# A change to a kernel

A Trainium2 kernel in Tile. Each change is traced through the code before it is run; then its result is given, and at the end why.

## The inputs

From the reference program:

~~~python
D_MODEL = 1024
BATCH = 1
SEQ = 256
DEPTH = 2
CHUNK = 64
Q_BLOCK = 128
SSD_HEADS = 8
SSD_HEAD_DIM = 64
SSD_WIDTH = SSD_HEADS * SSD_HEAD_DIM
SSD_GROUPS = 2
SSD_STATE = 128
SSD_CONV = 4
SSD_CHUNK = CHUNK
DIFF_HEADS = 4
DIFF_HEAD_DIM = 64
DIFF_V_DIM = 2 * DIFF_HEAD_DIM
DIFF_WIDTH = DIFF_HEADS * DIFF_V_DIM
ROT_DIM = DIFF_HEAD_DIM // 4
ROPE_THETA = 500000.0
MIX_WIDTH = SSD_WIDTH + DIFF_WIDTH
CONV_CH = SSD_WIDTH + 2 * SSD_GROUPS * SSD_STATE
QK_WIDTH = DIFF_HEADS * 2 * DIFF_HEAD_DIM
IN_SPLITS = (SSD_WIDTH, SSD_WIDTH + CONV_CH, SSD_WIDTH + CONV_CH + SSD_HEADS,
             SSD_WIDTH + CONV_CH + SSD_HEADS + QK_WIDTH,
             SSD_WIDTH + CONV_CH + SSD_HEADS + 2 * QK_WIDTH)
IN_COLS = SSD_WIDTH + CONV_CH + SSD_HEADS + 2 * QK_WIDTH + DIFF_WIDTH
D_FF = 2816
FFN_RES_WEIGHT = 0.5
DEEPNORM_ALPHA = (2 * DEPTH) ** 0.25
DEEPNORM_BETA = (8 * DEPTH) ** -0.25
N_SUB = 3
LN_EPS = 1e-5
~~~

The reference program's inputs, by name, type and shape:

~~~text
x: float32 [1, 256, 1024]
c: float32 [1, 1024]
positions: int32 [1, 256]
w_ada: float32 [2, 1024, 9216]
b_ada: float32 [2, 9216]
w_ffn_in: float32 [2, 2, 1024, 5632]
w_ffn_out: float32 [2, 2, 2816, 1024]
w_in: float32 [2, 1024, 3080]
conv_w: float32 [2, 4, 1024]
conv_b: float32 [2, 1024]
dt_bias: float32 [2, 8]
a_log: float32 [2, 8]
d_skip: float32 [2, 8]
ssd_norm_w: float32 [2, 512]
diff_lambda: float32 [2, 4, 64]
subln_w: float32 [2, 128]
w_out: float32 [2, 1024, 1024]
ln_g: float32 [2, 3, 1024]
ln_b: float32 [2, 3, 1024]
~~~

## The kernel

This version passes the check below. Parts that the changes do not touch are left out, as marked.

~~~python
import math
from contextlib import ExitStack
import numpy as np
import concourse.bass as bass
import concourse.tile as tile
from concourse import mybir
from concourse.masks import make_identity
from concourse._compat import with_exitstack
F32 = mybir.dt.float32
F32R = mybir.dt.float32r
BF16 = mybir.dt.bfloat16
I32 = mybir.dt.int32
AF = mybir.ActivationFunctionType
ALU = mybir.AluOpType
AX = mybir.AxisListType
PSUM = bass.MemoryType.PSUM
P = 128
D = 1024
KT = D // P
SEQ = 256
T = SEQ // P
DEPTH = 2
DFF = 2816
BC = 256
NB = DFF // BC
N_SUB = 3
ALPHA = (2 * DEPTH) ** 0.25
EPS = 1e-5
HEADS = 8
HD = 64
CHUNK = 64
ROPE_THETA = 500000.0
Z0, X0, DT0, Q0, K0, V0 = 0, 512, 1536, 1544, 2056, 2568
NA = 2
NDEF = 4
NW = 26
NRAW = 9
XAT = 2
AHEAD = 9
HIFIRST = 1
PRE = 2
MIX_ADA = (4, 0)
FFN_TO_MIX = ("d0,l,h,d1,d2,d3,0 mean,0 rstd,h,h,0 squares,h,l,0 rstd2,h,h,h,0 turn,1 gate,1 gate,0 us,0 u,1 mean,0,"
              "1 rstd,l,h,1 squares,s2,S0,L0,1 rstd2,l,L1,1 turn,S1,e,L3,1,U3,T3").split(",")
MIX_TO_FFN = ("l,d0,h,h,d1,d2,d3,0 mean,h,0 rstd,0 squares,l,0 rstd2,0 turn,1 gate,1 gate,h,0 us,0 u,1 mean,h,0,1 rstd,"
              "l,1 squares,T2,1 rstd2,U2,S0,L0,l,L1,1 turn,S1,L2,e,L3,U3,h,T3,1").split(",")
FFN_TO_FFN = ("h,l,d0,0 mean,d1,0 rstd,h,h,d2,d3,0 squares,l,0 rstd2,h,l,0 turn,h,1 gate,1 gate,0 us,0 u,1 mean,h,0,"
              "1 rstd,l,1 squares,s2,S0,L0,1 rstd2,l,L1,1 turn,S1,e,L3,T3,U3,h,1").split(",")
ORDERS = {"x": FFN_TO_MIX, "m": MIX_TO_FFN, "f": FFN_TO_FFN}
MIX = ("st 1,qk 0 1,ev 1 0,rope 0 0,st 1,small,ev 0 1,tqk 0 0,qk 1 1,rope 1 0,ev 1 1,st 1,st 1,st 1,st 2,st 1,"
       "tqk 1 0,dt,dtf,rope 0 1,xm 2,xm 3,st 1,tqk 0 1,rope 1 1,st 1,st 1,st 1,st 1,xe 2,st 1,sc 0,cums,tqk 1 1,"
       "sm 0,sc 1,xe 3,st 2,sm 1,xm 0,xe 0,cb 0,gram,st 1,st 1,xm 1,am 0,v 0,st 2,xe 1,ta 0,seg 0,sg 0,tx 1,vc 0,"
       "st 1,tx 0,am 1,cb 1,seg 1,st 1,v 1,vc 1,ta 1,st 1,av 0,y 0,st 1,sg 1,z 0,carry,gz 0,av 1,z 1,st 1,up z1,"
       "up w2,st 1,st 1,tf 0 1,y 1,st 2,st 1,st 1,flush,tf 0 0,rows,p 0 1,up w1,up w3,gz 1,flush,up w0,p 0 0,"
       "tf 1 1,tf 1 0,p 1 1,p 1 0,pre").split(",")
HEAD = ("b,n0,r0,a,n1,x0,a,a,a,c0,r1,x1,a,a,a,p0,a,p1,h,m,h,h,l,l,h,l,h,l,U00,a,U01,a,L00,L01,a,a,c0,U10,a,a,U11,"
        "a,h,a,p0,L10,p1,L11,+,h,m,k,h,h,h,l,l,U00,l,U01,l,h,l,L00,L01,e00,h,U10,e10,l,h,l,U11,t00,h,l,L10,t10,l,"
        "L11,h,l,e01,t01,h,l,e11,h,l,t11").split(",")
@with_exitstack
def kernel_body(
# ... lines 61 to 82 left out
):
    nc = tc.nc
    G = nc.gpsimd
    class Queue:
        strict = False
        def __init__(self, engine):
            self.engine, self.last, self.after = engine, None, None
        def __getattr__(self, op):
            emit = getattr(self.engine, op)
            def run(*args, **kwargs):
                ins = emit(*args, **kwargs)
                if self.strict:
                    tc.keep_in_program_order(ins)
                    self.last = ins.ins.name
                return ins
            return run
    V, S, PE = Queue(nc.vector), Queue(nc.scalar), Queue(nc.tensor)
    def in_order(on, pe=False):
        V.strict = S.strict = on
        PE.strict = on and pe
    def load(out, src):
        tc.keep_in_program_order(nc.sync.dma_start(out, src))
    cp = ctx.enter_context(tc.tile_pool(name="cp", bufs=1))
    wp = ctx.enter_context(tc.tile_pool(name="wp", bufs=NW))
    rp = ctx.enter_context(tc.tile_pool(name="rp", bufs=NRAW))
    hp = ctx.enter_context(tc.tile_pool(name="hp", bufs=NDEF + 1))
    tp = ctx.enter_context(tc.tile_pool(name="tp", bufs=2))
    sm = ctx.enter_context(tc.tile_pool(name="sm", bufs=3))
    pacc = ctx.enter_context(tc.tile_pool(name="pacc", bufs=4, space=PSUM))
    pgu = ctx.enter_context(tc.tile_pool(name="pgu", bufs=2, space=PSUM))
    pms = ctx.enter_context(tc.tile_pool(name="pms", bufs=2, space=PSUM))
    def wtile(shape, name, dt=F32):
        return wp.tile([P] + list(shape), dt, tag="w", name=name)
    def mps(name):
        return pms.tile([P, 512], F32, tag="ms", name=name)
    def gps(name):
        return pgu.tile([P, 512], F32, tag="gu", name=name)
    def aps(name):
        return [apt(f"{name}_{h}") for h in range(2)]
    def apt(name):
        return pacc.tile([P, 512], F32, tag="acc", name=name)
    def f(ap):
        return ap.bitcast(F32)
    def mm3(o, lh, ll, rh, rl, first, last):
        PE.matmul(o, lhsT=lh, rhs=rh, start=first, stop=False)
        PE.matmul(o, lhsT=lh, rhs=rl, start=False, stop=False)
        PE.matmul(o, lhsT=ll, rhs=rh, start=False, stop=last)
    def split(src, hi, lo):
        S.copy(hi, src)
        V.tensor_tensor(lo, src, f(hi), op=ALU.subtract)
    ident = cp.tile([P, P], F32, name="ident")
    make_identity(nc, ident)
    ones = cp.tile([P, P], F32, name="ones")
    G.memset(ones, 1.0)
    tri = cp.tile([P, P], F32, name="tri")
    G.affine_select(out=tri, in_=ones, compare_op=ALU.is_ge, fill=0.0, base=0,
                    pattern=[[1, P]], channel_multiplier=-1)
    gtm = cp.tile([P, P], F32, name="gtm")
    G.affine_select(out=gtm, in_=ones, compare_op=ALU.is_gt, fill=0.0, base=0,
                    pattern=[[-1, P]], channel_multiplier=1)
    neghalf = cp.tile([P, 16], F32, name="neghalf")
    G.memset(neghalf, -0.5)
    xs = cp.tile([P, T, D], F32, name="xs")
    uH = cp.tile([P, T, KT, P], F32R, name="uH")
    uL = cp.tile([P, T, KT, P], F32R, name="uL")
    def rstd(ms, n, name):
        r = sm.tile([P, 16], F32, tag="rs", name=name)
        G.tensor_tensor(r[:, :n], ms, neghalf[:, :n], op=ALU.pow)
        return r
    items = []
    pos = {"load": 0, "hi": 0, "lo": 0}
    raws, tiles, done = {}, {}, {}
    late = []
    def plan(kind, key, src):
        done[kind, key] = 2 * len(items) + 2
        items.append((kind, key, src))
    def issue_loads(upto):
        while pos["load"] < min(upto, 2 * len(items)):
            n = pos["load"]
            i, h = divmod(n, 2)
            kind, key, src = items[i]
            if kind == "pair":
                half = src[h].rearrange("(k p) c -> p k c", p=P)
            else:
                half = src.rearrange("(h k p) c -> h p k c", h=2, p=P)[h]
            shape = {"cols": [4, BC], "pair": [4, BC], "adh": [2, 512]}.get(kind, [1, D])
            raw = rp.tile([P] + shape, F32, tag="raw", name=f"raw_{key}_{h}")
            nc.sync.dma_start(raw, half)
            raws[n] = raw[:, 0, :] if shape[0] == 1 else raw
            pos["load"] += 1
    sel4 = cp.tile([P, 4], F32, name="sel4")
    G.affine_select(out=sel4, in_=ones[:, 0:4], compare_op=ALU.is_equal, fill=0.0, base=0,
                    pattern=[[-32, 4]], channel_multiplier=1)
    sel1 = cp.tile([P, 1], F32, name="sel_all")
    V.tensor_reduce(sel1, sel4, axis=AX.X, op=ALU.add)
    ADA = ("ada", "adh")
    def hi_step():
        n = pos["hi"]
        i, h = divmod(n, 2)
        kind, key, _ = items[i]
        if kind in ADA:
            return False
        issue_loads(n + 1)
        shape = [D] if kind == "rows" else [4, BC]
        ht, lt = [wtile(shape, f"{e}{key}_{h}", F32R) for e in "hl"]
        tiles.setdefault((kind, key), []).append((ht, lt))
        keep(S.copy(ht, raws[n]), "a")
        pos["hi"] += 1
        return True
    def hi(n):
        for _ in range(n):
            if pos["hi"] >= 2 * len(items) or pos["hi"] >= pos["load"] or not hi_step():
                return
    def step(n=1):
        for _ in range(n):
            k = pos["lo"]
            if k >= 2 * len(items):
                return
            i, h = divmod(k, 2)
            kind, key, _ = items[i]
            issue_loads(k + 1)
            if kind in ADA:
                pos["hi"] = max(pos["hi"], k + 1)
                {"ada": ada_step, "adh": adh_step}[kind](key, raws.pop(k), h)
            else:
                if pos["hi"] <= k:
                    hi_step()
                ht, lt = tiles[kind, key][h]
                keep(V.tensor_tensor(lt, raws.pop(k), f(ht), op=ALU.subtract), "v")
            pos["lo"] += 1
            issue_loads(k + 1 + AHEAD)
    stream = {}
    def order(ins, name):
        tc.add_manual_dep(ins.ins, name, mybir.DependencyInfo(
            mybir.DependencyClass.NoSync, mybir.DependencyReason.SCHED_ONLY), reason="order of issue")
    def keep(ins, e):
        stream[e] = ins.ins.name
        q = V if e == "v" else S
        if q.last and not q.strict:
            order(ins, q.last)
    def upto(kind, key):
        step(done[kind, key] - pos["lo"])
    def take(kind, key):
        upto(kind, key)
        return tiles.pop((kind, key))
    def flush():
        while late:
            late.pop(0)()
    cT = cp.tile([P, KT], F32, name="cT")
    cw = cp.tile([P, KT, 32], F32, name="cw")
    brs, bcol = [], []
    def setup_cond():
        crow = tp.tile([KT, P], F32, tag="row8", name="crow", bufs=1)
        nc.sync.dma_start(crow, c_in.rearrange("o (k p) -> (o k) p", p=P))
        nc.sync.dma_start(xs[:, 0, :], x_in[0, 0:P, :])
        for l in range(DEPTH):
            br = tp.tile([72, P], F32, tag=f"brow{l}", name=f"br{l}", bufs=1)
# ... lines 240 to 243 left out
        issue_loads(AHEAD)
        pc = mps("pc")
        PE.transpose(pc[:, :KT], crow, ident[:KT, :KT])
        S.activation(cT, pc[:, :KT], AF.Silu)
        V.tensor_copy(cw, cT.unsqueeze(2).broadcast_to([P, KT, 32]))
    def turn_bias():
        for l in range(DEPTH):
            pb = gps(f"pb{l}")
            PE.transpose(pb[:, :72], brs[l], ident[:72, :72])
            bt = cp.tile([P, 72], F32, name=f"bcol{l}")
            V.tensor_copy(bt, pb[:, :72])
            bcol.append(bt)
    mods, gates, adas = {}, {}, {}
    def plan_ada(l, ch, q):
        plan("ada", (l, ch, q), w_ada[l, q * 256:(q + 1) * 256, ch * D:(ch + 1) * D])
    def plan_mod(l, s):
        return [(l, 3 * s + w, q) for w in range(2) for q in range(4)]
    def plan_gate(l, s):
        return [(l, 3 * s + 2, q) for q in range(4)]
    def ada_step(key, raw, k):
        l, ch, q = key
        kt = 2 * q + k
        s, w = divmod(ch, 3)
        if kt == 0:
            adas[l, ch] = wtile([D], f"ada{l}_{ch}")
            if w == 2:
                G.memset(adas[l, ch], 0.0)
                nc.sync.dma_start(adas[l, ch][0:1, :], b_ada[l, ch * D:(ch + 1) * D].unsqueeze(0))
        acc = adas[l, ch]
        if kt == 0 and w < 2:
            keep(V.tensor_scalar(acc, raw, cT[:, 0:1], None, op0=ALU.mult), "v")
        else:
            keep(V.scalar_tensor_tensor(acc, raw, cT[:, kt:kt + 1], acc, op0=ALU.mult, op1=ALU.add), "v")
        if kt == KT - 1:
            late.append(lambda: ada_post(l, s, w, adas.pop((l, ch))))
    half_mods = {}
    def adh_step(key, raw, k):
        ch, h, q = key
        if ch == 1:
            if q == 0 and k == 0:
                half_mods[ch] = wtile([512], f"adv_{h}")
            acc = half_mods[ch]
            for i in range(2):
                kt = 4 * q + 2 * k + i
                if kt == 0:
                    V.tensor_scalar(acc, raw[:, i, :], cT[:, 0:1], None, op0=ALU.mult)
                else:
                    V.scalar_tensor_tensor(acc, raw[:, i, :], cT[:, kt:kt + 1], acc, op0=ALU.mult, op1=ALU.add)
            return
        if q == 0 and k == 0:
            half_mods[ch] = mps(f"adh{ch}_{h}")
        pa = half_mods[ch]
        for i in range(2):
            j = 32 * (2 * k + i)
            PE.matmul(pa[j:j + 32, :], lhsT=cw[:, 4 * q + 2 * k + i, :], rhs=raw[:, i, :],
                      start=(q == 0), stop=(q == 1), tile_position=(0, j))
    def adh_copy(h):
        cpy = wtile([512], f"adc_{h}")
        S.copy(cpy, half_mods[0])
        half_mods[0] = cpy
    def adh_post(ch, h):
        cpy = half_mods.pop(ch)
        if (0, 0) not in mods:
            mods[0, 0] = sm.tile([P, 2, KT], F32, tag="mod", name="mod0_0", bufs=3)
        pp = mps(f"pm_{ch}_{h}")
        for k in range(4):
            PE.matmul(pp[:, k:k + 1], lhsT=cpy[:, k * P:(k + 1) * P], rhs=ones[:, 0:1] if ch else sel1,
                      start=True, stop=True)
        V.scalar_tensor_tensor(mods[0, 0][:, ch, 4 * h:4 * h + 4], pp[:, 0:4], float(ch),
                               bcol[0][:, ch * KT + 4 * h:ch * KT + 4 * h + 4], op0=ALU.add, op1=ALU.add)
    def mod_cols(l, s, w, pp):
        ch = 3 * s + w
        if w == 0:
            mods[l, s] = sm.tile([P, 2, KT], F32, tag="mod", name=f"mod{l}_{s}", bufs=3)
        md = mods[l, s]
        bc = bcol[l][:, ch * KT:(ch + 1) * KT]
        if w == 0:
            V.tensor_tensor(md[:, 0, :], pp[:, :KT], bc, op=ALU.add)
        else:
            V.scalar_tensor_tensor(md[:, 1, :], pp[:, :KT], 1.0, bc, op0=ALU.add, op1=ALU.add)
    def ada_post(l, s, w, acc):
        ch = 3 * s + w
        if w == 2:
            gr = wtile([D], f"gate{l}_{s}")
            gates[l, s] = gr
            half = 1.0 if s == 1 else 0.5
            for h in range(2):
                pp = mps(f"pg{l}_{s}_{h}")
                PE.matmul(pp, lhsT=ones, rhs=acc[:, h * 512:(h + 1) * 512], start=True, stop=True)
                V.tensor_scalar(gr[:, h * 512:(h + 1) * 512], pp, 1.0, half, op0=ALU.add, op1=ALU.mult)
            return
        pr = mps(f"pr{l}_{ch}")
        for j in range(4):
            PE.matmul(pr[32 * j:32 * j + 32, 0:256], lhsT=ones[:, 0:32], rhs=acc[:, j * 256:(j + 1) * 256],
                      start=True, stop=True, tile_position=(0, 32 * j))
        cpy = wtile([256], f"adc{l}_{ch}")
        S.copy(cpy, pr[:, 0:256])
        pp = mps(f"pm{l}_{ch}")
        for k in range(2):
            PE.matmul(pp[:, k:8:2], lhsT=cpy[:, k * P:(k + 1) * P], rhs=sel4, start=True, stop=True)
        mod_cols(l, s, w, pp)
    HALF = (slice(0, 512), slice(512, 1024))
    junk = cp.tile([P, 512], BF16, name="junk")
    def neg_mean(total, name, other=None):
        m = sm.tile([P, 2], F32, tag="nm", name="nm" + name)
        if other is None:
            G.tensor_scalar(m[:, 0:1], total, -1.0 / (32 * D), None, op0=ALU.mult)
        else:
            V.tensor_scalar(m[:, 0:1], total, other, -1.0 / (32 * D), op0=ALU.add, op1=ALU.mult)
            unscaled(m)
        return m
    def unscaled(m):
        G.tensor_scalar(m[:, 1:2], m[:, 0:1], 32.0, None, op0=ALU.mult)
    def sum_sq(src, m, name):
        ss = sm.tile([P, 2], F32, tag="css", name="ss" + name)
        for h in range(2):
            S.activation(junk, src[:, HALF[h]], AF.Square, bias=m[:, 0:1], scale=1.0 / 32,
                                accum_out=ss[:, h:h + 1])
        return ss
    def rstd_of(ss, name):
        ve = sm.tile([P, 1], F32, tag="ve", name="ve" + name)
        V.tensor_scalar(ve, ss[:, 0:1], ss[:, 1:2], EPS, op0=ALU.add, op1=ALU.add)
        return rstd(ve, 1, "r" + name)
    def turn_norm(l, s, t, m, r, h, pt):
        xn = tp.tile([P, 512], F32, tag="u", name=f"xn{l}_{s}_{t}_{h}")
        V.tensor_scalar(xn, xs[:, t, HALF[h]], m[:, 1:2], r[:, 0:1], op0=ALU.add, op1=ALU.mult)
        for k in range(4):
            PE.transpose(pt[:, k * P:(k + 1) * P], xn[:, k * P:(k + 1) * P], ident)
        return pt
    def modulate(l, s, pts):
        md = mods[l, s]
        us = {}
        for i, (t, h) in enumerate(pts):
            us[t, h] = tp.tile([P, 4, P], F32, tag="u", name=f"um{l}_{s}_{t}_{h}")
            for k in range(4):
                o, src, kk = us[t, h][:, k, :], pts[t, h][:, k * P:(k + 1) * P], 4 * h + k
                sh, sc = [md[:, w, kk:kk + 1] for w in range(2)]
                if i == 0:
                    S.activation(o, src, AF.Identity, bias=sh, scale=sc)
                else:
                    V.tensor_scalar(o, src, sc, sh, op0=ALU.mult, op1=ALU.add)
        yield "us"
        uh, ul = [{(t, h): a[:, t, 4 * h:4 * h + 4, :] for t, h in pts} for a in (uH, uL)]
        for p in pts:
            S.copy(uh[p], us[p])
        yield "u"
        for p in pts:
            V.tensor_tensor(ul[p], us[p], f(uh[p]), op=ALU.subtract)
    def first_stats(t):
        nm = f"i{t}"
        s1 = sm.tile([P, 2], F32, tag="s1", name="s1" + nm)
        for h in range(2):
            V.tensor_reduce(s1[:, h:h + 1], xs[:, t, HALF[h]], axis=AX.X, op=ALU.add)
        m = neg_mean(s1[:, 0:1], nm, s1[:, 1:2])
        return m, sum_sq(xs[:, t, :], m, nm)
    def ln_rows(l, s):
        lg = wtile([D], f"lg{l}_{s}")
        nc.sync.dma_start(lg, ln_g[l, s].partition_broadcast(P))
        lb = wtile([D], f"lb{l}_{s}")
        nc.sync.dma_start(lb, ln_b[l, s].partition_broadcast(P))
        slb = sm.tile([P, 1], F32, tag="slb", name=f"slb{l}_{s}", bufs=2)
        S.activation(lb, lb, AF.Identity, accum_out=slb)
        return lg, lb, slb
    def next_sub(l, s):
        if s < N_SUB - 1:
            return l, s + 1
        return (l + 1, 0) if l < DEPTH - 1 else None
    def finish(l, s, t, acc, rows):
        lg, lb, slb = rows
        nm = f"p{l}_{s}_{t}"
        x = xs[:, t, :]
        s1 = sm.tile([P, 2], F32, tag="s1", name="s1" + nm)
        for h in range(2):
            hs = HALF[h]
            V.tensor_tensor(acc[h], acc[h], gates[l, s][:, hs], op=ALU.mult)
            yield "gate"
            V.scalar_tensor_tensor(x[:, hs], x[:, hs], ALPHA, acc[h], op0=ALU.mult, op1=ALU.add,
                                   accum_out=s1[:, h:h + 1])
        m = neg_mean(s1[:, 0:1], nm, s1[:, 1:2])
        yield "mean"
        ss = sum_sq(x, m, nm)
        sq = sm.tile([P, 3], F32, tag="sq1", name="sq" + nm)
        for h, hs in enumerate(HALF):
            V.scalar_tensor_tensor(acc[h], x[:, hs], m[:, 1:2], lg[:, hs], op0=ALU.add, op1=ALU.mult,
                                   accum_out=sq[:, h:h + 1])
        r = rstd_of(ss, nm)
# ... lines 430 to 432 left out
        if nx is None:
            for h, hs in enumerate(HALF):
                V.scalar_tensor_tensor(x[:, hs], acc[h], r[:, 0:1], lb[:, hs], op0=ALU.mult, op1=ALU.add)
                nc.sync.dma_start(out[0, t * P:(t + 1) * P, hs], x[:, hs])
            return
        n2 = sm.tile([P, 1], F32, tag="n2", name="n2" + nm)
        G.tensor_scalar(n2, sq[:, 2:3], r[:, 0:1], slb[:, 0:1], op0=ALU.mult, op1=ALU.add)
        V.scalar_tensor_tensor(x[:, HALF[0]], acc[0], r[:, 0:1], lb[:, HALF[0]], op0=ALU.mult, op1=ALU.add)
        m = neg_mean(n2, "q" + nm)
        V.scalar_tensor_tensor(x[:, HALF[1]], acc[1], r[:, 0:1], lb[:, HALF[1]], op0=ALU.mult, op1=ALU.add)
        unscaled(m)
        ss = sum_sq(x, m, "q" + nm)
        yield "squares"
        r = rstd_of(ss, "m" + nm)
        yield "rstd2"
        pts = {(t, h): turn_norm(*nx, t, m, r, h, mps(f"pt{nm}_{h}")) for h in range(2)}
        yield "turn"
        yield from modulate(*nx, pts)
    def advance(chain, stage=None):
        for at in chain:
            if at == stage:
                return
    def cross(l, s, accs, rows, nxt, defer):
        c0, c1 = [finish(l, s, t, accs[t], rows) for t in range(T)]
        if nxt is None:
            for d in defer:
                d()
        in_order(True)
        if nxt is None:
            advance(c0)
# ... lines 463 to 480 left out
        in_order(False)
    def form_a(o, t, w, parts=None, first=True, last=True):
        if parts is None:
            for kt in range(KT):
                wh, wl = w[kt // 4]
                mm3(o, uH[:, t, kt, :], uL[:, t, kt, :], wh[:, kt % 4, :], wl[:, kt % 4, :], kt == 0, kt == KT - 1)
            return
        for n, p in enumerate(parts):
            a, b = ((uH, 0), (uL, 0), (uH, 1))[p]
            for kt in range(KT):
                PE.matmul(o, lhsT=a[:, t, kt, :], rhs=w[kt // 4][b][:, kt % 4, :],
                          start=(first and n == 0 and kt == 0), stop=(last and n == len(parts) - 1 and kt == KT - 1))
    def form_b(o, w, j):
        sl = slice(j * P, (j + 1) * P)
        for kt in range(KT):
            wh, wl = w[kt // 4]
            mm3(o, wh[:, kt % 4, sl], wl[:, kt % 4, sl], uH[:, :, kt, :], uL[:, :, kt, :], kt == 0, kt == KT - 1)
    def part_group(sub, b, parts):
        sub.got = getattr(sub, "got", {})
        n = sub.got[b] = sub.got.get(b, 0) + len(parts)
        return n == len(parts), n == 6
    class Ffn:
        def __init__(self, l, s, ada):
            self.l, self.s = l, s
            self.win, self.wout = w_ffn_in[l, s // 2], w_ffn_out[l, s // 2]
            self.nm = f"{l}{s}"
            self.wa, self.hts, self.wos, self.oa = {}, {}, {}, {}
            self.accs = [None, None]
            self.ada = list(ada)
        def plan_in(self, b):
            plan("cols", f"g{self.nm}_{b}", self.win[:, b * BC:(b + 1) * BC])
            plan("cols", f"u{self.nm}_{b}", self.win[:, DFF + b * BC:DFF + (b + 1) * BC])
        def plan_out(self, b):
            plan("rows", f"o{self.nm}_{b}", self.wout[b * BC:(b + 1) * BC, :])
        def plan(self):
            for b in range(NA):
                self.plan_in(b)
# ... lines 518 to 532 left out
        def weights(self, b):
            return take("cols", f"g{self.nm}_{b}"), take("cols", f"u{self.nm}_{b}")
        def htile(self, b):
            self.hts[b] = (hp.tile([P, 2, SEQ], F32R, tag="hH", name=f"hH{self.nm}_{b}"),
                           hp.tile([P, 2, SEQ], F32R, tag="hL", name=f"hL{self.nm}_{b}"))
        def evac(self, o, name):
            sg = tp.tile([P, BC], F32, tag="sg", name="sg" + name)
            S.activation(sg, o[:, 0:BC], AF.Silu)
            hf = tp.tile([P, BC], F32, tag="hf", name="hf" + name)
            V.tensor_tensor(hf, o[:, BC:2 * BC], sg, op=ALU.mult)
            return hf
        def mm_a(self, t, b):
            w = self.wa.setdefault(b, {})
            o = gps(f"oa{self.nm}_{t}{b}")
            for i in range(2):
                if i not in w:
                    w[i] = take("cols", f"{'gu'[i]}{self.nm}_{b}")
                form_a(o[:, i * BC:(i + 1) * BC], t, w[i], (0, 2, 1) if b < HIFIRST else None)
            self.oa[t, b] = o
        def evac_a(self, t, b):
            self.oa[t, b] = self.evac(self.oa[t, b], f"a{self.nm}_{t}{b}")
        def turn_a(self, t, b):
            hf = self.oa.pop((t, b))
            if t == 0:
                self.htile(b)
            hH, hL = self.hts[b]
            pt = mps(f"ph{self.nm}_{t}{b}")
            for j in range(2):
                PE.transpose(pt[:, j * P:(j + 1) * P], hf[:, j * P:(j + 1) * P], ident)
            ptv = pt[:, 0:BC].rearrange("p (j c) -> p j c", j=2)
            split(ptv, hH[:, :, t * P:(t + 1) * P], hL[:, :, t * P:(t + 1) * P])
        def plan_head(self):
            for h in range(2):
                for ch in range(2):
                    for q in range(2):
                        plan("adh", (ch, h, q), w_ada[0, q * 512:(q + 1) * 512, ch * D + h * 512:ch * D + (h + 1) * 512])
                r = slice(h * 512, (h + 1) * 512)
                for b in range(NA):
                    plan("pair", f"{b}_{h}", [self.win[r, c + b * BC:c + (b + 1) * BC] for c in (0, DFF)])
# ... lines 572 to 624 left out
        def start(self, p, parts):
            b, i = divmod(p, 2)
            key = f"{'gu'[i]}{self.nm}_{b}"
            if (0, b) not in self.oa:
                self.oa[0, b] = gps(f"oa{self.nm}_0{b}")
            o = self.oa[0, b][:, i * BC:(i + 1) * BC]
            w = self.wa.setdefault(b, {})
            if i not in w:
                w[i] = take("cols", key)
            form_a(o, 0, w[i], parts, *self.group(b, parts))
        def evac0(self):
            self.evac_a(0, 0)
        def out_mm(self, t, b, j, halves=(0, 1)):
            if self.accs[t] is None:
                self.accs[t] = aps(f"acc{self.nm}_{t}")
            if b not in self.wos:
                self.wos[b] = take("rows", f"o{self.nm}_{b}")
            hH, hL = self.hts[b]
            wh, wl = self.wos[b][j]
            tk = slice(t * P, (t + 1) * P)
            for h in halves:
                cs = slice(h * 512, (h + 1) * 512)
                mm3(self.accs[t][h], hH[:, j, tk], hL[:, j, tk], wh[:, cs], wl[:, cs],
                    b == 0 and j == 0, b == NB - 1 and j == 1)
        def out_both(self, b, j):
            self.out_mm(0, b, j)
            if b < NB - NDEF:
                self.out_mm(1, b, j)
        def rest(self, nxt):
            if (self.l, self.s) == (0, 0):
                self.head()
            else:
                self.first()
            self.blocks(nxt)
# ... lines 659 to 676 left out
        def blocks(self, nxt):
            upto("rows", f"o{self.nm}_{0}")
            for b in range(NA - 1):
                for j in range(2):
                    self.out_both(b, j)
            rows = None
            for b in range(NA, NB):
                step(self.mark[b] - pos["lo"])
# ... lines 685 to 688 left out
                if b == NB - 1:
                    rows = ln_rows(self.l, self.s)
                    target = done["rows", f"o{self.nm}_{b}"] + (PRE if nxt else 0)
                else:
                    target = self.mark[b + 1]
                for j in range(2):
# ... lines 695 to 700 left out
                    hH, hL = self.hts[b]
                    split(hf, hH[:, j, :], hL[:, j, :])
                    flush()
            for h in range(2):
# ... lines 705 to 708 left out
            if nxt is None:
                defer = [lambda h=h: [self.out_mm(1, b, j, (h,)) for b in range(NB - NDEF, NB) for j in range(2)]
                         for h in range(2)]
            cross(self.l, self.s, self.accs, rows, nxt, defer)
    fold = cp.tile([16, HEADS], F32, name="fold")
    V.tensor_tensor(fold, ident[0:16, 0:8], ident[0:16, 8:16], op=ALU.add)
    inv2pi = 1.0 / (2.0 * math.pi)
    cs_t = cp.tile([P, T, 2, 8], F32, name="cs_t")
    lam_t = cp.tile([P, DEPTH], F32, name="lam_t")
    nega = cp.tile([P, DEPTH * HEADS], F32, name="nega")
    dtb = cp.tile([P, DEPTH * HEADS], F32, name="dtb")
    dsk = cp.tile([P, DEPTH * HEADS], F32, name="dsk")
    early = {}
    def load_mixer():
        early["posi"] = posi = sm.tile([P, T], I32, tag="posi", name="posi", bufs=1)
        for t in range(T):
            load(posi[:, t:t + 1], positions[0:1, t * P:(t + 1) * P].rearrange("o p -> p o"))
        for row, src in ((nega, a_log), (dtb, dt_bias), (dsk, d_skip)):
            load(row, src.rearrange("l h -> (l h)").partition_broadcast(P))
        early["dl"] = lt = tp.tile([P, DEPTH * 2, 2, 64], F32, tag="snw", name="dl", bufs=1)
        load(lt.rearrange("p a b d -> p (a b d)"),
             diff_lambda.rearrange("l r d -> (l r d)").partition_broadcast(P))
    def setup_mixer():
        posi, lt = early["posi"], early["dl"]
        inv = np.float32(ROPE_THETA) ** (-np.arange(8, dtype=np.float32) * np.float32(2.0) / np.float32(16))
        posf = sm.tile([P, T], F32, tag="posf", name="posf", bufs=1)
        V.tensor_copy(posf, posi)
        ang = sm.tile([P, T, 8], F32, tag="ang", name="ang", bufs=1)
        for j in range(8):
            V.tensor_scalar(ang[:, :, j], posf, float(inv[j]), None, op0=ALU.mult)
        MAGIC = 12582912.0
        kk = sm.tile([P, T, 8], F32, tag="kk", name="kk", bufs=1)
        V.tensor_scalar(kk, ang, inv2pi, None, op0=ALU.mult)
        V.tensor_scalar(kk, kk, MAGIC, None, op0=ALU.add)
        V.tensor_scalar(kk, kk, MAGIC, None, op0=ALU.subtract)
# ... lines 744 to 750 left out
        sh = sm.tile([P, T, 8], F32, tag="sh", name="sh", bufs=1)
        S.activation(sh, ang, AF.Sin, scale=0.5)
        V.tensor_tensor(sh, sh, sh, op=ALU.mult)
        V.tensor_scalar(cs_t[:, :, 0, :], sh, -2.0, 1.0, op0=ALU.mult, op1=ALU.add)
        S.activation(nega, nega, AF.Exp)
        V.tensor_scalar(nega, nega, -1.0, None, op0=ALU.mult)
        V.tensor_scalar(dsk, dsk, 0.5, None, op0=ALU.mult)
        V.tensor_tensor(lt[:, :, 0, :], lt[:, :, 0, :], lt[:, :, 1, :], op=ALU.mult)
        le = sm.tile([P, DEPTH * 2], F32, tag="le", name="le", bufs=1)
# ... lines 760 to 765 left out
    class Mixer:
        def __init__(self, l, ada, gate):
            self.l, self.ada, self.gate = l, ada, gate
            self.win, self.wo2d = w_in[l], w_out[l]
            self.nm = f"x{l}"
            self.w, self.o = {}, {}
            self.qk = None
        def plan_cols(self, key, c0):
            plan("cols", key + self.nm, self.win[:, c0:c0 + BC])
        def plan(self):
            for i, c0 in enumerate((Q0, Q0 + BC, K0, K0 + BC)):
                self.plan_cols(f"qk{i}", c0)
        def plan_rest(self):
            for b in (2, 3, 0, 1):
                self.plan_cols(f"c{b}", X0 + b * BC)
            for n in "vz":
                for i in range(2):
                    self.plan_cols(f"{n}{i}", (V0 if n == "v" else Z0) + i * BC)
            for a in self.gate:
                plan_ada(*a)
            for a in self.ada:
                plan_ada(*a)
            for q in (2, 3, 0, 1):
                plan("rows", f"w{q}{self.nm}", self.wo2d[q * 256:(q + 1) * 256, :])
        def proj(self, i, t):
            o = gps(f"oqk{self.nm}_{t}{i}")
            for j in range(2):
                k = 2 * i + j
                if k not in self.w:
                    self.w[k] = take("cols", f"qk{k}{self.nm}")
                form_a(o[:, j * BC:(j + 1) * BC], t, self.w[k], (0, 2, 1) if i < HIFIRST else None)
            self.o[i, t] = o
        def evac(self, i, t):
            S.copy(self.qk[i][:, t, :], self.o.pop((i, t)))
        group = part_group
        def start(self, p, parts):
            i, j = divmod(p, 2)
            if p == 0 and self.qk is None:
                self.qk = [wtile([T, 512], f"qk{self.nm}_{i}") for i in range(2)]
            if (i, 0) not in self.o:
                self.o[i, 0] = gps(f"oqk{self.nm}_0{i}")
            o = self.o[i, 0][:, j * BC:(j + 1) * BC]
            if p not in self.w:
                self.w[p] = take("cols", f"qk{p}{self.nm}")
            form_a(o, 0, self.w[p], parts, *self.group(i, parts))
        def evac0(self):
            self.evac(0, 0)
        def rest(self, nxt):
            mixer(self, nxt)
    def mixer(mx_, nxt):
# ... lines 816 to 819 left out
        cvr = tp.tile([40, P], F32, tag="cvr", name="cvr" + nm, bufs=1)
        load(cvr[0:32, :], conv_w[l].rearrange("i (c p) -> (i c) p", p=P))
        load(cvr[32:40, :], conv_b[l].rearrange("(c p) -> c p", p=P))
        wdt = sm.tile([P, KT, HEADS], F32, tag="wdt", name="wdt" + nm, bufs=1)
        load(wdt, win[:, DT0:DT0 + HEADS].rearrange("(k p) c -> p k c", p=P))
        snw = tp.tile([P, 512], F32, tag="snw", name="snw" + nm, bufs=1)
        load(snw, ssd_norm_w[l].partition_broadcast(P))
        sbw = tp.tile([P, P], F32, tag="sbw", name="sbw" + nm, bufs=1)
        load(sbw, subln_w[l].partition_broadcast(P))
        qkT = [wtile([4, SEQ], f"qkT{nm}_{i}") for i in range(2)]
        qT, kT = qkT
        def rope(i, t):
            qv = qk[i][:, t, :].rearrange("p (m d) -> p m d", m=8)
            tr = sm.tile([P, 4, 8, 8], F32, tag="rope", name=f"rope{nm}_{i}{t}", bufs=1)
            co = cs_t[:, t, 0, :].unsqueeze(1).broadcast_to([P, 8, 8])
            si = cs_t[:, t, 1, :].unsqueeze(1).broadcast_to([P, 8, 8])
            t1, t2 = qv[:, :, 0:8], qv[:, :, 8:16]
            V.tensor_tensor(tr[:, 0], t1, co, op=ALU.mult)
            V.tensor_tensor(tr[:, 1], t2, si, op=ALU.mult)
            V.tensor_tensor(tr[:, 2], t2, co, op=ALU.mult)
            V.tensor_tensor(tr[:, 3], t1, si, op=ALU.mult)
            V.tensor_tensor(t1, tr[:, 0], tr[:, 1], op=ALU.subtract)
            V.tensor_tensor(t2, tr[:, 2], tr[:, 3], op=ALU.add)
        def turn_qk(i, t):
            pt = mps(f"pqk{nm}_{i}{t}")
            for p_ in range(4):
                PE.transpose(pt[:, p_ * P:(p_ + 1) * P], qk[i][:, t, p_ * P:(p_ + 1) * P], ident)
            S.copy(qkT[i][:, :, t * P:(t + 1) * P], pt.rearrange("p (a b) -> p a b", a=4))
        xcx = wtile([4, SEQ], "xcx" + nm)
        xcb = wtile([4, SEQ], "xcb" + nm)
        cv = sm.tile([P, 5, 8], F32, tag="cv", name="cv" + nm, bufs=1)
        xo = {}
        def xbc_mm(b):
            w = take("cols", f"c{b}{nm}")
            o = gps(f"oc{nm}_{b}")
            for j in range(2):
                form_b(o[:, j * BC:(j + 1) * BC], w, j)
            xo[b] = o
        def xbc_evac(b):
            o = xo.pop(b)
            for j in range(2):
                ct = 2 * b + j
                oj = o[:, j * BC:(j + 1) * BC]
                ca = tp.tile([P, SEQ], F32, tag="sg", name=f"ca{nm}_{ct}")
                S.activation(ca, oj, AF.Identity, scale=cv[:, 3, ct:ct + 1], bias=cv[:, 4, ct:ct + 1])
                for sft in range(1, 4):
                    V.scalar_tensor_tensor(ca[:, sft:], oj[:, :SEQ - sft], cv[:, 3 - sft, ct:ct + 1], ca[:, sft:],
                                           op0=ALU.mult, op1=ALU.add)
                th = tp.tile([P, SEQ], F32, tag="hf", name=f"th{nm}_{ct}")
                S.activation(th, ca, AF.Tanh, scale=0.5)
                dst = (xcx if ct < 4 else xcb)[:, ct % 4, :]
                V.scalar_tensor_tensor(dst, th, 1.0, ca, op0=ALU.add, op1=ALU.mult)
        wdc = sm.tile([P, KT, 2 * HEADS], F32R, tag="wdc", name="wdc" + nm, bufs=1)
        wdh, wdl = wdc[:, :, 0:HEADS], wdc[:, :, HEADS:2 * HEADS]
        bcs = [P, T, HEADS]
        dt = sm.tile(bcs, F32, tag="dt", name="dt" + nm, bufs=1)
        aa = sm.tile(bcs, F32, tag="aa", name="aa" + nm, bufs=1)
        dth = sm.tile(bcs, F32, tag="dth", name="dth" + nm, bufs=1)
        def hb(row):
            return row[:, l * HEADS:(l + 1) * HEADS].unsqueeze(1).broadcast_to(bcs)
        def sx(name):
            return sm.tile(bcs, F32, tag="sx", name=name + nm, bufs=6)
        def dt_mm():
            pf_ = mps("pdf" + nm)
            for kt in range(KT):
                PE.matmul(pf_[0:16, 0:SEQ], lhsT=wdc[:, kt, :], rhs=uH[:, :, kt, :], start=(kt == 0), stop=False)
                PE.matmul(pf_[0:8, 0:SEQ], lhsT=wdh[:, kt, :], rhs=uL[:, :, kt, :], start=False, stop=(kt == KT - 1))
            df = tp.tile([16, SEQ], F32, tag="sg", name="df" + nm)
            S.copy(df, pf_[0:16, 0:SEQ])
            pdt = mps("pdt" + nm)
            for t in range(T):
                PE.matmul(pdt[:, t * 8:(t + 1) * 8], lhsT=df[:, t * P:(t + 1) * P], rhs=fold, start=True, stop=True)
            dx = sx("dx")
            V.tensor_tensor(dx, pdt[:, :16].rearrange("p (t h) -> p t h", t=T), hb(dtb), op=ALU.add)
            da = sx("da")
            V.scalar_tensor_tensor(da, dx, -1.0, dx, op0=ALU.mult, op1=ALU.max)
            de = sx("de")
            S.activation(de, da, AF.Exp, scale=-1.0)
            return dx, de
        def dt_finish(dx, de):
# ... lines 900 to 915 left out
        def tok_mm(n, t):
            if n not in mx_.w:
                mx_.w[n] = [take("cols", f"{n}{i}{nm}") for i in range(2)]
            o = gps(f"o{n}{nm}_{t}")
            for i in range(2):
                form_a(o[:, i * BC:(i + 1) * BC], t, mx_.w[n][i])
            if t == T - 1:
                del mx_.w[n]
            zv[n, t] = o
        ycat = {}
        def kept(i, name):
            return hp.tile([P, 512], F32, tag="hL" if i else "hH", name=name + nm)
        def brief(name):
            return tp.tile([P, 512], F32, tag="u", name=name + nm)
        def yc(t, half):
            if (t, half) not in ycat:
                ycat[t, half] = kept(half, f"yc{t}{half}")
            return ycat[t, half]
        at, eps_o = {}, {}
        def scores_mm(t):
            nk = (t + 1) * P
            if t == 0:
                scv = [[b.rearrange("p (h k) -> p h k", h=4)] for b in aps(f"sc{nm}_0")]
            else:
                scv = [[b.rearrange("p (h k) -> p h k", h=2) for b in aps(f"sc{nm}_1{j}")] for j in range(2)]
            at[t] = scv
            n = 4 // len(scv[0])
            for h in range(4):
                for j in range(2):
                    PE.matmul(scv[j][h // n][:, h % n, :], lhsT=qT[64 * j:64 * j + 64, h, t * P:(t + 1) * P],
                              rhs=kT[64 * j:64 * j + 64, h, 0:nk], start=True, stop=True)
        def softmax(t):
            nk = (t + 1) * P
            scv = at[t]
            pr = [wtile([4, nk], f"pr{nm}_{t}{j}") for j in range(2)]
            mx = sm.tile([P, 8], F32, tag="mx", name=f"mx{nm}_{t}", bufs=2)
            ssum = sm.tile([P, 8], F32, tag="ss", name=f"ss{nm}_{t}", bufs=2)
            for j in range(2):
# ... lines 954 to 958 left out
                for h in range(4):
                    S.activation(pr[j][:, h, :], scv[j][h // n][:, h % n, :], AF.Exp, bias=mx[:, 4 * j + h:4 * j + h + 1],
                                 scale=0.125, accum_out=ssum[:, 4 * j + h:4 * j + h + 1])
            at[t] = pr, ssum
        def combine(t):
            pr, ssum = at[t]
            V.reciprocal(ssum[:, 4:8], ssum[:, 4:8])
            V.scalar_tensor_tensor(ssum[:, 4:8], ssum[:, 0:4], lam_t[:, l:l + 1], ssum[:, 4:8],
                                   op0=ALU.mult, op1=ALU.mult)
            for h in range(4):
                V.scalar_tensor_tensor(pr[0][:, h, :], pr[1][:, h, :], ssum[:, 4 + h:5 + h], pr[0][:, h, :],
                                       op0=ALU.mult, op1=ALU.add)
            ep = sm.tile([P, 4], F32, tag="ep", name=f"ep{nm}_{t}", bufs=2)
            V.scalar_tensor_tensor(ep, ssum[:, 0:4], EPS, ssum[:, 0:4], op0=ALU.mult, op1=ALU.mult)
            eps_o[t] = ep
            at[t] = pr[0]
        def turn_a(t):
            aT = wtile([T, 4, P], f"aT{nm}_{t}")
            for kt in range(t + 1):
                pt = mps(f"paT{nm}_{t}{kt}")
                for h in range(4):
                    PE.transpose(pt[:, h * P:(h + 1) * P], at[t][:, h, kt * P:(kt + 1) * P], ident)
                S.copy(aT[:, kt], pt.rearrange("p (h k) -> p h k", h=4))
            at[t] = aT
        def av(t, vt):
            aT = at.pop(t)
            po = mps(f"po{nm}_{t}")
            for h in range(4):
                for kt in range(t + 1):
# ... lines 988 to 990 left out
            so = sm.tile([P, 4], F32, tag="so", name=f"so{nm}_{t}")
# ... lines 992 to 1000 left out
        ecs = sm.tile([P, 16], F32, tag="ecs", name="ecs" + nm, bufs=1)
        def h3(ap):
            return ap.rearrange("p (h d) -> p h d", h=HEADS)
        def hbc(ap):
            return ap.unsqueeze(2).broadcast_to([P, HEADS, HD])
        def cums():
            pcs = mps("pcs" + nm)
            PE.matmul(pcs[:, 0:8], lhsT=gtm, rhs=aa[:, 0, :], start=True, stop=True)
            PE.matmul(pcs[:, 8:16], lhsT=tri, rhs=aa[:, 1, :], start=True, stop=True)
            S.activation(ecs, pcs[:, 0:16], AF.Exp)
        def gram():
            g_ = gm[0] = wtile([2, 3, P], "gm" + nm)
            for g in range(2):
                Bt, Ct = xcb[:, g, :], xcb[:, 2 + g, :]
                pg = mps(f"pgm{nm}_{g}")
                PE.matmul(pg[:, 0:SEQ], lhsT=Bt[:, 0:P], rhs=Ct, start=True, stop=True)
                PE.matmul(pg[:, SEQ:SEQ + P], lhsT=Bt[:, P:SEQ], rhs=Ct[:, P:SEQ], start=True, stop=True)
                V.scalar_tensor_tensor(g_[:, g, 0, :], pg[:, 0:P], 0.25, tri, op0=ALU.mult, op1=ALU.mult)
                V.scalar_tensor_tensor(g_[:, g, 1, :], pg[:, SEQ:SEQ + P], 0.25, tri, op0=ALU.mult, op1=ALU.mult)
                V.tensor_scalar(g_[:, g, 2, :], pg[:, P:SEQ], 0.25, None, op0=ALU.mult)
        xd = wtile([T, 512], "xd" + nm)
        xk = wtile([T, 512], "xk" + nm)
        def turn_x(t):
            pt = mps(f"pxs{nm}_{t}")
            for i in range(4):
                PE.transpose(pt[:, i * P:(i + 1) * P], xcx[:, i, t * P:(t + 1) * P], ident)
            V.tensor_tensor(h3(xd[:, t, :]), h3(pt), hbc(dth[:, t, :]), op=ALU.mult)
            V.tensor_tensor(h3(xk[:, t, :]), h3(pt), hbc(dsk[:, l * HEADS:(l + 1) * HEADS]), op=ALU.mult)
        ssd = {}
        def seg_pre(t):
            am = wtile([HEADS, P], f"am{nm}_{t}")
            for h in range(HEADS):
                S.activation(am[:, h, :], gtm, AF.Identity, scale=aa[:, t, h:h + 1])
            ssd[t] = am
        def seg(t):
            am = ssd[t]
            mt = wtile([HEADS, P], f"mt{nm}_{t}")
            for g in range(2):
                ps = mps(f"pse{nm}_{t}{g}")
                for h in range(4):
                    PE.matmul(ps[:, h * P:(h + 1) * P], lhsT=am[:, 4 * g + h, :], rhs=tri, start=True, stop=True)
                S.activation(mt[:, 4 * g:4 * g + 4, :], ps.rearrange("p (h k) -> p h k", h=4), AF.Exp)
            ssd[t] = mt
        def seg_mul(t):
            mt = ssd[t]
            for g in range(2):
                mg = mt[:, 4 * g:4 * g + 4, :]
                V.tensor_tensor(mg, mg, gm[0][:, g, t, :].unsqueeze(1).broadcast_to([P, 4, P]), op=ALU.mult)
        def carry():
            xe = brief("xe")
            V.tensor_tensor(h3(xe), h3(xd[:, 0, :]), hbc(ecs[:, 0:8]), op=ALU.mult)
            pf = mps("pf" + nm)
            for g in range(2):
                PE.matmul(pf[:, g * 256:(g + 1) * 256], lhsT=gm[0][:, g, 2, :], rhs=xe[:, g * 256:(g + 1) * 256],
                          start=True, stop=True)
            yo = brief("yo")
            V.tensor_tensor(h3(yo), h3(pf), hbc(ecs[:, 8:16]), op=ALU.mult)
            V.tensor_tensor(xk[:, 1, :], xk[:, 1, :], yo, op=ALU.add)
        yvt = []
        def y_mm(t):
            mt = ssd.pop(t)
            pd = mps(f"pd{nm}_{t}")
            for h in range(HEADS):
                PE.matmul(pd[:, h * HD:(h + 1) * HD], lhsT=mt[:, h, :], rhs=xd[:, t, h * HD:(h + 1) * HD],
                          start=True, stop=True)
            yvt.append(kept(t, f"yv{t}"))
            V.tensor_tensor(yvt[t], pd, xk[:, t, :], op=ALU.add)
        def gate_z(t):
            o = zv.pop(("z", t))
            yv = yvt[t]
            zt = brief(f"zt{t}")
            S.activation(zt, o, AF.Tanh, scale=0.5)
            V.scalar_tensor_tensor(zt, zt, 1.0, o, op0=ALU.add, op1=ALU.mult)
            V.tensor_tensor(yv, yv, zt, op=ALU.mult)
            sy = sm.tile([P, 2], F32, tag="sy", name=f"sy{nm}_{t}")
            for g in range(2):
                gs = slice(g * 256, (g + 1) * 256)
                S.activation(zt[:, gs], yv[:, gs], AF.Square, accum_out=sy[:, g:g + 1])
            V.tensor_scalar(sy, sy, 0.25 / 256.0, EPS, op0=ALU.mult, op1=ALU.add)
            r = rstd(sy, 2, f"ry{nm}_{t}")
            y = yc(t, 0)
            for g in range(2):
                gs = slice(g * 256, (g + 1) * 256)
                V.scalar_tensor_tensor(y[:, gs], yv[:, gs], r[:, g:g + 1], snw[:, gs], op0=ALU.mult, op1=ALU.mult)
        def to_feature(t, half):
            y = yc(t, half)
            pt = mps(f"py{nm}_{t}{half}")
            for k in range(4):
                PE.transpose(pt[:, k * P:(k + 1) * P], y[:, k * P:(k + 1) * P], ident)
            split(pt.rearrange("p (k c) -> p k c", k=4), uH[:, t, 4 * half:4 * half + 4, :],
                  uL[:, t, 4 * half:4 * half + 4, :])
        wo = {}
        accs = {}
        def proj(t, half):
            if t not in accs:
                accs[t] = aps(f"acc{nm}_{t}")
            for k in range(4 * half, 4 * half + 4):
                if k // 2 not in wo:
                    wo[k // 2] = take("rows", f"w{k // 2}{nm}")
                wh, wl = wo[k // 2][k % 2]
                for h in range(2):
                    cs = slice(h * 512, (h + 1) * 512)
                    mm3(accs[t][h], uH[:, t, k, :], uL[:, t, k, :], wh[:, cs], wl[:, cs],
                        half == 1 and k == 4, half == 0 and k == 3)
        def upto_(name):
            upto("cols" if name[0] == "z" else "rows", name + nm)
        def small():
            pcv = mps("pcv" + nm)
            PE.transpose(pcv[:, :40], cvr, ident[:40, :40])
            V.tensor_copy(cv.rearrange("p a b -> p (a b)"), pcv[:, :40])
            V.tensor_scalar(snw, snw, 0.5, None, op0=ALU.mult)
            V.tensor_scalar(sbw, sbw, 1.0 - lam_init, None, op0=ALU.mult)
            split(wdt, wdh, wdl)
        vt, held = [], {}
        def v_copy(t):
            vt.append(kept(t, f"vt{t}"))
            S.copy(vt[t], zv.pop(("v", t)))
        ops = dict(qk=mx_.proj, ev=mx_.evac, small=small, rope=rope, tqk=turn_qk, st=step,
# ... lines 1119 to 1121 left out
                   y=y_mm, av=lambda t: av(t, vt), z=lambda t: tok_mm("z", t), carry=carry, flush=flush,
                   gz=gate_z, pre=lambda: step(PRE), tf=to_feature, p=proj, up=upto_, rows=lambda: held.update(rows=ln_rows(l, s)))
        for fn in MIX:
            name, *args = fn.split()
            ops[name](*[int(a) if a.isdigit() else a for a in args])
        rows = held["rows"]
        cross(l, s, accs, rows, nxt, [])
    ms, gs = [[[fn(l, s) for s in range(N_SUB)] for l in range(DEPTH)] for fn in (plan_mod, plan_gate)]
# ... lines 1130 to 1144 left out
_INS = ['x', 'c', 'positions', 'w_ada', 'b_ada', 'w_ffn_in', 'w_ffn_out', 'w_in', 'conv_w', 'conv_b',
        'dt_bias', 'a_log', 'd_skip', 'ssd_norm_w', 'diff_lambda', 'subln_w', 'w_out', 'ln_g', 'ln_b']
_OUTS = [((1, 256, 1024), 'float32')]
def kernel(**inputs):
# ... lines 1149 to 1155 left out
    for name in _INS:
        a = _np.ascontiguousarray(inputs[name])
        arrays[f"in_{name}_dram"] = a
        args.append(nc.dram_tensor(f"in_{name}_dram", a.shape, _mybir.dt.from_np(a.dtype), kind="ExternalInput").ap())
    for i, (shape, dtype) in enumerate(_OUTS):
        dt = _mybir.dt.from_np(_np.dtype(dtype))
        args.append(nc.dram_tensor(f"out_{i}_dram", shape, dt, kind="ExternalOutput").ap())
# ... lines 1163 to 1168 left out
~~~

## The check

Each version is built for the chip and then run in the instruction-level simulator with its race detector on. The run must end, and the outputs must be finite and agree with the reference within bounds. A version can fail by a data race, a semaphore race, a deadlock, NaN or inf, wrong values, a read of memory that it has not written, or a refusal by the build. The simulator fills memory that was never written with NaN and refuses most reads of bytes that still belong to an earlier tile. Tile gives a tile its slot at its first write; tiles of one tag take their slots in the order in which the code first writes them, while other ready work may be reordered; a deadlock over slots is found when the kernel is built.

## Change 1, to the kernel above

~~~diff
--- before.py
+++ after.py
@@ -175,6 +175,8 @@
                     pattern=[[-32, 4]], channel_multiplier=1)
     sel1 = cp.tile([P, 1], F32, name="sel_all")
     V.tensor_reduce(sel1, sel4, axis=AX.X, op=ALU.add)
+    first32 = cp.tile([P, P], F32R, name="first32")
+    S.activation(first32, ones, AF.Copy, scale=sel1[:, 0:1])
     ADA = ("ada", "adh")
     def hi_step():
         n = pos["hi"]
@@ -315,33 +317,39 @@
         ch = 3 * s + w
         if w == 0:
             mods[l, s] = sm.tile([P, 2, KT], F32, tag="mod", name=f"mod{l}_{s}", bufs=3)
-        md = mods[l, s]
-        bc = bcol[l][:, ch * KT:(ch + 1) * KT]
+        md = mods[l, s][:, w, :].rearrange("p (j k) -> p j k", k=2)
+        bc = bcol[l][:, ch * KT:(ch + 1) * KT].rearrange("p (j k) -> p j k", k=2)
         if w == 0:
-            V.tensor_tensor(md[:, 0, :], pp[:, :KT], bc, op=ALU.add)
+            V.tensor_tensor(md, pp, bc, op=ALU.add)
         else:
-            V.scalar_tensor_tensor(md[:, 1, :], pp[:, :KT], 1.0, bc, op0=ALU.add, op1=ALU.add)
+            V.scalar_tensor_tensor(md, pp, 1.0, bc, op0=ALU.add, op1=ALU.add)
     def ada_post(l, s, w, acc):
         ch = 3 * s + w
+        pr = mps(f"pr{l}_{ch}")
+        for j in range(4):
+            PE.matmul(pr[32 * j:32 * j + 32, 0:256], lhsT=ones[:, 0:32], rhs=acc[:, j * 256:(j + 1) * 256],
+                      start=True, stop=True, tile_position=(0, 32 * j))
         if w == 2:
             gr = wtile([D], f"gate{l}_{s}")
             gates[l, s] = gr
             half = 1.0 if s == 1 else 0.5
+            cpy = wtile([2, 256], f"adg{l}_{ch}", F32R)
+            split(pr[:, 0:256], cpy[:, 0], cpy[:, 1])
             for h in range(2):
                 pp = mps(f"pg{l}_{s}_{h}")
-                PE.matmul(pp, lhsT=ones, rhs=acc[:, h * 512:(h + 1) * 512], start=True, stop=True)
+                for i in range(2):
+                    rows = slice(64 * h + 32 * i, 64 * h + 32 * i + 32)
+                    for e in range(2):
+                        PE.matmul(pp[:, i * 256:(i + 1) * 256], lhsT=first32[rows, :], rhs=cpy[rows, e],
+                                  start=(e == 0), stop=(e == 1), tile_position=(rows.start, 0))
                 V.tensor_scalar(gr[:, h * 512:(h + 1) * 512], pp, 1.0, half, op0=ALU.add, op1=ALU.mult)
             return
-        pr = mps(f"pr{l}_{ch}")
-        for j in range(4):
-            PE.matmul(pr[32 * j:32 * j + 32, 0:256], lhsT=ones[:, 0:32], rhs=acc[:, j * 256:(j + 1) * 256],
-                      start=True, stop=True, tile_position=(0, 32 * j))
         cpy = wtile([256], f"adc{l}_{ch}")
         S.copy(cpy, pr[:, 0:256])
         pp = mps(f"pm{l}_{ch}")
         for k in range(2):
-            PE.matmul(pp[:, k:8:2], lhsT=cpy[:, k * P:(k + 1) * P], rhs=sel4, start=True, stop=True)
-        mod_cols(l, s, w, pp)
+            PE.transpose(pp[:, k * P:(k + 1) * P], cpy[:, k * P:(k + 1) * P], ident)
+        mod_cols(l, s, w, pp[:, 0:256].rearrange("p (k j r) -> p j k r", k=2, j=4)[:, :, :, 0])
     HALF = (slice(0, 512), slice(512, 1024))
     junk = cp.tile([P, 512], BF16, name="junk")
     def neg_mean(total, name, other=None):
~~~

### Trace

1. The hunks in order.
- Hunk 1 adds `first32`, a [128, 128] F32R tile in `cp`, written by a ScalarE Copy of `ones` with `scale=sel1[:, 0:1]`.
- Hunk 2a (`mod_cols`) views `md` and `bc` as [128, 4, 2], and `pp` arrives as a view already.
- Hunk 2b moves the four `pr` matmuls (tag "ms", `pms` bufs=2) ahead of the `w == 2` branch, so gates use them too.
- Hunk 2c adds `cpy` (tag "w", [128, 2, 256] F32R) and replaces the one gate matmul per `h` by four K=32 matmuls into `pp` (tag "ms") with `tile_position=(rows.start, 0)`.
- Hunk 2d replaces the `sel4` matmuls by two transposes into `pp[:, 0:256]`, read through a strided view.

2. `first32`. `sel4` is 1 where p − 32j = 0, so `sel1` is 1 at partitions 0, 32, 64, 96 and 0 elsewhere. `V.tensor_reduce(sel1, ...)` is written before the Copy reads it, and Tile tracks that read. `first32[p, :]` equals `sel1[p]` over all 128 columns, exact in F32R. ScalarE already writes F32R tiles in `split`. Whether Copy accepts a per-partition pointer scale: the Trainium skill notes that Copy gets its own operand handling and does not say more. This leaves a small chance of a refusal by the build. Growth is 512 bytes per partition; the SBUF total cannot be formed with lines left out.

3. `pr` for a gate. `acc` is zeroed by `G.memset(adas[l, ch], 0.0)`, row 0 takes the bias, and all 128 partitions accumulate over kt = 0..7. For j = 0..3, `pr[32j:32j+32, 0:256]` receives the column sums of `acc[:, 256j:256j+256]`, equal on all 32 rows. These four matmuls have row position 0 and columns 0, 32, 64, 96: different column tiles, disjoint quadrants, each with its own `start=True`. All 128 partitions of columns 0:256 are written before `split(pr[:, 0:256], ...)` reads them.

4. The split. `S.copy(cpy[:, 0], pr)` comes first, then `V.tensor_tensor(cpy[:, 1], pr, f(hi))` with one PSUM input. VectorE reads `hi`, so it starts after ScalarE's read of the bank completes. Both halves of `cpy` are fully written, 2048 bytes, below the 4096 bytes of the "w" slot. The two reads cannot collide.

5. Slots. Tag "ms" has two: `pr` takes slot A and `pg_0` slot B, and `pg_1` needs A. A is released after the split, which depends only on `pr`. In tag "w", `cpy` is first written before `gr` and while `acc` is live. Previously `acc` and `gr` overlapped; now `acc` and `cpy` do, then `cpy` and `gr`, since `acc` is released after the `pr` matmuls. The local peak stays at two tiles, so no new cycle over slots shows in the printed lines. The callers of `flush` are partly left out.

6. Gate values, loops run by hand.
- h=0, i=0: rows 0:32, output `pp[:, 0:256]`, tile (0, 0), e = 0, 1.
- h=0, i=1: rows 32:64, output `pp[:, 256:512]`, tile (32, 0).
- h=1, i=0: rows 64:96, output `pp[:, 0:256]`, tile (64, 0).
- h=1, i=1: rows 96:128, output `pp[:, 256:512]`, tile (96, 0).
Each group picks row 32(2h+i) of hi plus lo, which is gate columns 256(2h+i) onward, placed at `gr` column 512h + 256i. The mapping agrees. The tile row equals the start partition of both operands, as the Trainium skill, "TensorE: Matmul & The Clock Gate", requires.

7. Written-bits. The `start=True` at i=1 clears the bits of the whole bank on all four quadrants. The i=0 group has its e=1 matmul earlier in program order and gets no further write; only bits are cleared, so its data stay. In issue order the sums are right.

8. Bank sharing. Do two row tiles write one bank with nothing between them? `pp = mps(f"pg{l}_{s}_{h}")` is one [128, 512] fp32 tile, 2048 bytes, one bank. `lhsT=first32[rows, :]` has 128 columns, so every matmul writes all four quadrants. At h=0 the matmul (i=0, e=1) on row tile 0 is followed directly by (i=1, e=0) on row tile 32, into the same bank and quadrants. The Trainium skill, "PSUM — Partial Sum Buffer", states that different row tiles may not access one bank at the same time, that software has to synchronise them, and that this raises the collision error at four or more fp32 columns; here there are 256. Matmuls start and complete in order, but those on different row tiles run overlapped, starts a few nanoseconds apart. Tile gives two TensorE instructions queue order only. No reader of `pp` sits between the two groups: `V.tensor_scalar(gr..., pp, ...)` comes after both, and both inputs are ready before i=0. Program order through `PE.strict` adds no completion wait. The conflict stands, and it repeats at h=1 between row tiles 64 and 96.

9. Cross-check against `scores_mm`, which also uses row tiles (partitions 0:64 for j=0, 64:128 for j=1). At t=0, `scv[j]` is a separate `apt` tile per j; at t=1 each j has its own pair from `aps`. Each row tile has its own bank there. The new gate code is the only printed place where two row tiles share one PSUM tile.

10. The modulation path. The transpose gives `pp[c, 128k + p] = cpy[p, 128k + c]`, which is the sum for column 256(p//32) + 128k + c. The view splits 256 as k=2, j=4, r=32; r=0 gives feature block 2j + k at [c, j, k]. `md` and `bc` as "(j k)" with k=2 index 2j + k as well, matching the old `pp[:, k:8:2]`. Both fp32 transposes use the full array and write disjoint columns 0:128 and 128:256. Every element read was written, and one input only is in PSUM. This path closes with correct values.

11. Weighing. Values, shapes, slots and written-bits close in steps 3 to 7 and 10. A refusal over the pointer scale on Copy, F32R operands in a 32-row tile, or SBUF room is possible and would come first, but no printed line shows one. The shared bank of step 8 is present on every schedule, at the first gate's `ada_post`, h=0. The expected failure is a PSUM bank conflict between row tiles 0 and 32 writing `pg`, reported as a data race.

Verdict before the run: it fails with a data race (chance of passing: 17 in 100).

### Result

The version failed with a data race.

~~~text
PsumBankConflict: PSUM bank conflict (core 0): PE WRITE(pg0_0_0_1875) and the earlier PE WRITE(pg0_0_0_1875) both use PSUM bank 6, partitions 0-31, and nothing orders them: the earlier instruction is PE instruction #1021 and engine PE is only synchronized with PE instructions through #1011. PSUM collision: two Tensor Engine matmuls from different row tiles (stationary operands at SBUF partitions 0 and 32, tiling mode 32x128) write the same PSUM bank quadrant (partitions 0-127 and 0-127) without ordering. The PE array runs different row tiles of one tiling mode concurrently; on trn2 this is NRT error 1004 (PSUM_COLLISION) at 4 or more fp32 columns per matmul and silently wrong sums at 1-2 columns.
Prior Instruction I-1877 :  PE Matmult wait:S[DVE_49]>=186 out=[dt.float32@pg0_0_0_1875_set:[[512, 128], [1, 256]]] in=[dt.float32r@adg0_2_1872_set+256:[[512, 32], [1, 256]], dt.float32r@first32_102_set:[[128, 32], [1, 128]]] start_tensor_calc=False stop_tensor_calc=True tile_size=(32, 128) tile_position=(0, 0) 
Current Instruction I-1878 :  PE Matmult out=[dt.float32@pg0_0_0_1875_set+256:[[512, 128], [1, 256]]] in=[dt.float32r@adg0_2_1872_set+16384:[[512, 32], [1, 256]], dt.float32r@first32_102_set+4096:[[128, 32], [1, 128]]] start_tensor_calc=True stop_tensor_calc=False tile_size=(32, 128) tile_position=(32, 0) 
~~~

## Trying a fix

Step 8 found this fault. I-1877 is the matmul at h=0, i=0, e=1 on row tile 0, and I-1878 is the one at i=1, e=0 on row tile 32; both write `pg0_0_0`, bank 6. PE instruction #1021 has no completion wait before the second write. The fix tried here gives each row tile its own PSUM tile.

~~~diff
--- before.py
+++ after.py
@@ -336,12 +336,11 @@
             cpy = wtile([2, 256], f"adg{l}_{ch}", F32R)
             split(pr[:, 0:256], cpy[:, 0], cpy[:, 1])
-            for h in range(2):
-                pp = mps(f"pg{l}_{s}_{h}")
-                for i in range(2):
-                    rows = slice(64 * h + 32 * i, 64 * h + 32 * i + 32)
-                    for e in range(2):
-                        PE.matmul(pp[:, i * 256:(i + 1) * 256], lhsT=first32[rows, :], rhs=cpy[rows, e],
-                                  start=(e == 0), stop=(e == 1), tile_position=(rows.start, 0))
-                V.tensor_scalar(gr[:, h * 512:(h + 1) * 512], pp, 1.0, half, op0=ALU.add, op1=ALU.mult)
+            for n in range(4):
+                pp = mps(f"pg{l}_{s}_{n}")
+                rows = slice(32 * n, 32 * n + 32)
+                for e in range(2):
+                    PE.matmul(pp[:, 0:256], lhsT=first32[rows, :], rhs=cpy[rows, e],
+                              start=(e == 0), stop=(e == 1), tile_position=(rows.start, 0))
+                V.tensor_scalar(gr[:, n * 256:(n + 1) * 256], pp[:, 0:256], 1.0, half, op0=ALU.add, op1=ALU.mult)
             return
         cpy = wtile([256], f"adc{l}_{ch}")
~~~

Each row tile now writes one `pg` tile, and a slot is reused only after `V.tensor_scalar` has read the earlier tile, so the bank changes row tiles behind a completion wait. The gate uses five "ms" tiles instead of three, an odd count as before, and each is read before the next needs its slot. The four slices cover `gr` in full. SBUF use is unchanged. What remains is a fault in later gates or in the transposes that the first stop hid. Chance of passing: 88 in 100.

The patched version passed the check.

The pass confirms the sums, the four-slice write of `gr`, and that no slot deadlock arises; the patched version was not run on a chip. The patch cures the fault: row tiles still run in the gate, and neighbouring ones never share a live bank. It gives up the shared `pg` tile, so `V.tensor_scalar` runs four times per gate instead of twice. The printed code shows no other place to mend.

## Why change 1 failed

The rule comes from the Trainium skill, "PSUM — Partial Sum Buffer": different row tiles must not access one bank at the same time, and software has to order them. TensorE queue order does not do that.

Before the change, the gate matmul used the full array (`lhsT=ones`), one matmul per `pg` tile, so no second row tile existed to collide with.

A run on the chip would be expected to fail too: that skill page reports error 1004 at four or more fp32 columns, and these write 256 (not run on a chip).

The trace in hindsight. Step 8 decided it: it named the pair of matmuls and their tile before the run. One clause of it is not borne out: it says that both inputs are ready before i=0, but I-1877 (i=0, e=1) waits on VectorE, which writes the low half `cpy[:, 1]`, so that half is ordered only from that matmul on. Both are ready before i=1, which is all that the argument needs.

The simulator ran, so the build accepted the pointer scale on Copy, F32R operands in a 32-row tile and the SBUF growth, and found no slot deadlock (steps 2, 5, 11). Step 5 rested partly on left-out callers of `flush`. It also says that `acc` and `cpy` overlap in tag "w", which the code does not bear out: `cpy` is first written by the split, which waits for the four `pr` matmuls, and these are the last reads of `acc`. The local peak of two tiles comes from `cpy` and `gr` alone, so that conclusion holds. The repeat at h=1 between row tiles 64 and 96 follows from the code but was not reached; in the patched version these two write separate tiles. `first32`, the split and the transpose path (steps 2, 4, 10) stand unchanged in the patched version, whose pass supports them in the simulator.

To carry over. When a change adds matmuls whose `tile_position` rows differ, check that each row tile writes its own PSUM tile, or that a completion wait separates them. Disjoint columns of one bank and TensorE queue order do not protect them.
